# A change to a kernel

A Trainium2 kernel in Tile. Each change is traced through the code before it is run; then its result is given, and at the end why.

## The inputs

From the reference program:

~~~python
D_MODEL = 1024
BATCH = 1
SEQ = 1024
DEPTH = 2
DEC_BATCH = 8
DEC_SEQ = 8
PAST_LEN = 8192
PAGE_SIZE = 128
EPS = 1e-6
N_EVEN = (DEPTH + 1) // 2
N_ODD = DEPTH // 2
D_POOL = D_MODEL // 2
POOL_WINDOWS = (2, 4, 8, 16)
POOL_GROUPS = len(POOL_WINDOWS)
POOL_GC = D_POOL // POOL_GROUPS
POOL_PREV = max(POOL_WINDOWS) - 1
D_CONV = D_MODEL // 2
CONV_W = 3
D_AB_IN = D_POOL + 3 * D_CONV
D_SGU = D_MODEL
SGU_HEADS = 8
SGU_HD = D_SGU // SGU_HEADS
CHUNK = 128
D_FF = 4 * D_MODEL
kernel_name = "hybrid_pool_conv_sgu_decoder_step"
_drawn_inputs = setup_inputs
def setup_inputs(seed: int = 0) -> dict:
    key = jax.random.key(seed)
    ks = jax.random.split(key, 24)
    nrm = lambda k, shape, sc: jax.random.normal(k, shape, jnp.float32) * sc
    gain = lambda k, shape: 1.0 + 0.05 * jax.random.normal(k, shape, jnp.float32)
    return {
        "x_prompt": nrm(ks[0], (BATCH, SEQ, D_MODEL), 1.0),
        "x_sample": nrm(ks[1], (DEC_BATCH, DEC_SEQ, D_MODEL), 1.0),
        "state_pool": nrm(ks[2], (N_EVEN, DEC_BATCH, POOL_PREV, D_POOL), 1.0),
        "state_conv": nrm(ks[3], (N_EVEN, DEC_BATCH, CONV_W - 1, D_CONV), 1.0),
        "g_mix_pre": gain(ks[4], (DEPTH, D_MODEL)),
        "g_mix_post": gain(ks[5], (DEPTH, D_MODEL)),
        "g_ffn_pre": gain(ks[6], (DEPTH, D_MODEL)),
        "g_ffn_post": gain(ks[7], (DEPTH, D_MODEL)),
        "w_in_ab": nrm(ks[8], (N_EVEN, D_MODEL, D_AB_IN), D_MODEL ** -0.5),
        "w_pool_grp": nrm(ks[9], (N_EVEN, POOL_GROUPS, POOL_GC, POOL_GC), POOL_GC ** -0.5),
        "pool_scale": gain(ks[10], (N_EVEN, D_POOL)),
        "conv_w": nrm(ks[11], (N_EVEN, CONV_W, D_CONV), CONV_W ** -0.5),
        "w_out_ab": nrm(ks[12], (N_EVEN, D_POOL + D_CONV, D_MODEL), (D_POOL + D_CONV) ** -0.5),
        "w_uv": nrm(ks[13], (N_ODD, D_MODEL, 2 * D_SGU), D_MODEL ** -0.5),
        "g_v": gain(ks[14], (N_ODD, D_SGU)),
        "w_spatial": nrm(ks[15], (N_ODD, SGU_HEADS, CHUNK, CHUNK), CHUNK ** -0.5),
        "b_spatial": gain(ks[16], (N_ODD, SGU_HEADS, CHUNK)),
        "w_out_c": nrm(ks[17], (N_ODD, D_SGU, D_MODEL), D_SGU ** -0.5),
        "w_up": nrm(ks[18], (DEPTH, D_MODEL, D_FF), D_MODEL ** -0.5),
        "w_down": nrm(ks[19], (DEPTH, D_FF, D_MODEL), D_FF ** -0.5),
    }
def setup_inputs(seed=0):
    import zlib
    import numpy as np
    out = dict(_drawn_inputs(seed))
    spreads = {}
    factors = {}
    for name, (base, spread) in spreads.items():
        noise = np.random.default_rng([zlib.crc32(name.encode()), seed]).standard_normal(out[name].shape)
        drawn = base * np.exp(spread * noise) if base else spread * noise
        out[name] = __import__('jax').numpy.asarray(drawn.astype(out[name].dtype))
    for name, factor in factors.items():
        out[name] = (out[name] * factor).astype(out[name].dtype)
    return out
~~~

## The kernel

This version passes the check below.

~~~python
from collections import deque
from contextlib import ExitStack
import concourse.bass as bass
import concourse.tile as tile
from concourse import mybir
from concourse.masks import make_identity
from concourse._compat import with_exitstack
F32 = mybir.dt.float32
F32R = mybir.dt.float32r
AF = mybir.ActivationFunctionType
ALU = mybir.AluOpType
AX = mybir.AxisListType
P = 128
D = 1024
KT = D // P
EPS = 1e-6
CH = [(0, 384), (384, 384), (768, 320)]
NC = len(CH)
PROMPT2 = 256
NSLOT = 8
E_STEPS = 1
U_STEPS = 7
F_STEPS = 3
WINDOWS = (2, 4, 8, 16)
G_MIX_PRE, G_MIX_POST, G_FFN_PRE, G_FFN_POST, G_V, G_PS, G_CW = 0, 16, 32, 48, 64, 72, 76
class Weights:
    def __init__(self, nc, raw_pool, w_pool):
        self.nc, self.raw_pool, self.w_pool = nc, raw_pool, w_pool
        self.src, self.tiles, self.plan = [], {}, deque()
        self.started = 0
    def add(self, shape, views):
        ids = []
        for v in views:
            ids.append(len(self.src))
            self.src.append((shape, v))
        return ids
    def col(self, w, c0):
        v = w.rearrange("(k p) n -> p k n", p=P)[:, :, c0:c0 + P]
        self.plan.append((4, self.add((4, P), [v[:, 0:4], v[:, 4:8]])))
    def rows(self, w, starts):
        vs = [w[r:r + P, :].rearrange("p (k n) -> p k n", k=KT) for r in starts]
        lo = self.add((4, P), [v[:, 0:4] for v in vs])
        hi = self.add((4, P), [v[:, 4:8] for v in vs])
        for p in zip(lo, hi):
            self.plan.append((4, list(p)))
    def blk(self, w, k0, c0):
        v = w.rearrange("(k p) n -> p k n", p=P)[:, k0:k0 + 4, c0:c0 + 256]
        self.plan.append((2, self.add((2, 256), [v[:, 0:2], v[:, 2:4]])))
    def take(self, k):
        return [self.plan.popleft() for _ in range(k)]
    def prep(self):
        if self.started == len(self.src):
            return
        nc, i = self.nc, self.started
        self.started += 1
        (a, b), v = self.src[i]
        wt = self.w_pool.tile([P, 2, a, b], F32R, name="w", tag="w")
        self.tiles[i] = wt
        raw = self.raw_pool.tile([P, a, b], F32, name="raw", tag="raw")
        nc.sync.dma_start(out=raw, in_=v)
        nc.scalar.copy(out=wt[:, 0], in_=raw)
        nc.vector.tensor_tensor(out=wt[:, 1], in0=raw, in1=wt[:, 0].bitcast(F32), op=ALU.subtract)
    def get(self, piece, k):
        per, ids = piece
        t = self.tiles[ids[k // per]]
        return t[:, 0, k % per, :], t[:, 1, k % per, :]
    def done(self, piece, half=None):
        for s in (0, 1) if half is None else (half,):
            del self.tiles[piece[1][s]]
            self.prep()
@with_exitstack
def decoder_step(ctx: ExitStack, tc: tile.TileContext, I, O):
    nc = tc.nc
    (y_prompt, y_sample, npool_p, npool_s, nconv_p, nconv_s, nv_s) = O
    const = ctx.enter_context(tc.tile_pool(name="const", bufs=1))
    h_pool = ctx.enter_context(tc.tile_pool(name="h", bufs=1))
    a_pool = ctx.enter_context(tc.tile_pool(name="acc", bufs=1))
    x_pool = ctx.enter_context(tc.tile_pool(name="x", bufs=1))
    f_pool = ctx.enter_context(tc.tile_pool(name="f", bufs=3))
    w_pool = ctx.enter_context(tc.tile_pool(name="w", bufs=NSLOT))
    raw_pool = ctx.enter_context(tc.tile_pool(name="raw", bufs=3))
    rb_pool = ctx.enter_context(tc.tile_pool(name="rb", bufs=1))
    mix_pool = ctx.enter_context(tc.tile_pool(name="mix", bufs=1))
    bh_pool = ctx.enter_context(tc.tile_pool(name="bh", bufs=3))
    tmp_pool = ctx.enter_context(tc.tile_pool(name="tmp", bufs=5))
    sm = ctx.enter_context(tc.tile_pool(name="sm", bufs=2))
    ps_pool = ctx.enter_context(tc.tile_pool(name="ps", bufs=6, space=bass.MemoryType.PSUM))
    aux_pool = ctx.enter_context(tc.tile_pool(name="aux", bufs=2, space=bass.MemoryType.PSUM))
    dram = ctx.enter_context(tc.tile_pool(name="dram", bufs=1, space=bass.MemoryType.DRAM))
    W = Weights(nc, raw_pool, w_pool)
    def psum():
        return ps_pool.tile([P, 512], F32, name="ps", tag="ps")
    def aux():
        return aux_pool.tile([P, 512], F32, name="aux", tag="aux")
    def tmp():
        return tmp_pool.tile([P, 384], F32, name="tmp", tag="tmp")
    def fslot(c, dtype=F32R):
        return f_pool.tile([P, 2, CH[c][1]], dtype, name=f"f{c}", tag=f"f{c}")
    bg = deque()
    def pump(k):
        while k > 0 and bg:
            try:
                next(bg[0])
                k -= 1
            except StopIteration:
                bg.popleft()
    def drain():
        while bg:
            pump(1)
    ident = const.tile([P, P], F32, name="ident")
    make_identity(nc, ident)
    fold = const.tile([P, P], F32, name="fold")
    nc.vector.memset(fold, 0.0)
    for a in range(-3, 4):
        nc.gpsimd.affine_select(out=fold, in_=fold, pattern=[[-1, P]], compare_op=ALU.not_equal,
                                fill=1.0 / D, base=32 * a, channel_multiplier=1)
    eps_t = const.tile([P, 1], F32, name="eps_t")
    nc.vector.memset(eps_t, EPS)
    rc = const.tile([P, 4, 16], F32, name="rc")
    for i, w in enumerate(WINDOWS):
        nc.vector.memset(rc[:, i, :], 1.0 / w)
        for t in range(w - 1):
            nc.vector.memset(rc[:, i, t:t + 1], 1.0 / (t + 1))
    stage = [a_pool.tile([P, 3 if c < 2 else 2, D], F32, name=f"st{c}", tag=f"acc{c}") for c in range(NC)]
    stage_s = h_pool.tile([P, D], F32, name="st_s", tag="hl2")
    def staged(c, j):
        return stage_s[0:64] if (c, j) == (2, 2) else stage[c][:, j]
    def load_tokens(c, js=(0, 1, 2)):
        for j in js:
            r = CH[c][0] + j * P
            src = I["x_sample"].rearrange("b t d -> (b t) d") if (c, j) == (2, 2) else I["x_prompt"][0, r:r + P, :]
            nc.sync.dma_start(out=staged(c, j), in_=src)
    warm = const.tile([P, 1], F32, name="warm")
    nc.scalar.activation(out=warm, in_=eps_t, func=AF.Sqrt)
    load_tokens(0, [0])
    gin = tmp_pool.tile([P, P], F32, name="gin", tag="tmp")
    for q, (nm, o, r, v) in enumerate((
        ("g_mix_pre", G_MIX_PRE, 16, "l (k p) -> (l k) p"),
        ("g_mix_post", G_MIX_POST, 16, "l (k p) -> (l k) p"),
        ("g_ffn_pre", G_FFN_PRE, 16, "l (k p) -> (l k) p"),
        ("g_ffn_post", G_FFN_POST, 16, "l (k p) -> (l k) p"),
        ("g_v", G_V, 8, "l (k p) -> (l k) p"),
        ("pool_scale", G_PS, 4, "l (k p) -> (l k) p"),
        ("conv_w", G_CW, 12, "l w (k p) -> (l w k) p"),
    )):
        nc.sync.dma_start(out=gin[o:o + r, :], in_=I[nm].rearrange(v, p=P))
        if q in (2, 5):
            load_tokens(0, [1 + q // 3])
    gp = aux()
    nc.tensor.transpose(gp[:, 0:88], gin[0:88, :], ident[0:88, 0:88])
    gains = const.tile([P, 88], F32, name="gains")
    nc.vector.tensor_copy(out=gains, in_=gp[:, 0:88])
    def gcol(j):
        return gains[:, j:j + 1]
    w_in, w_out = I["w_in_ab"][0], I["w_out_ab"][0]
    U_, X_, B_, C_ = 0, 512, 1024, 1536
    for i in range(4):
        for o in (C_, X_, U_) if i == 0 else (U_, C_, X_):
            W.col(w_in, o + i * P)
        if 0 < i < 3:
            W.rows(w_out, [(i - 1) * P, 512 + (i - 1) * P])
        W.col(w_in, B_ + i * P)
    W.rows(w_out, [2 * P, 512 + 2 * P, 3 * P, 512 + 3 * P])
    FFN_PLAN = [("U", [0, 1, 2, 3]), ("D", [0, 1]), ("U", [4]), ("D", [2, 3])]
    for b in range(2, 14):
        FFN_PLAN += [("U", [2 * b + 1, 2 * b + 2]), ("D", [2 * b, 2 * b + 1])]
    FFN_PLAN += [("U", [29, 30, 31]), ("E", [28, 29, 30, 31])]
    SGU_PLAN = [("U", [0, 1, 2]), ("D", [0, 1]), ("U", [3, 4]), ("D", [2, 3]), ("U", [5, 6, 7]), ("E", [4, 5, 6, 7])]
    def list_plan(plan, wu, wd):
        for kind, ts_ in plan:
            if kind == "U":
                for j in ts_:
                    W.col(wu, j * P)
            else:
                W.rows(wd, [j * P for j in ts_])
    list_plan(FFN_PLAN, I["w_up"][0], I["w_down"][0])
    for cb in range(4):
        for kh in range(2):
            W.blk(I["w_uv"][0], kh * 4, D + cb * 256)
    list_plan(SGU_PLAN, I["w_uv"][0], I["w_out_c"][0])
    list_plan(FFN_PLAN, I["w_up"][1], I["w_down"][1])
    take = W.take
    for _ in range(3):
        W.prep()
    load_tokens(1)
    for _ in range(NSLOT - 3):
        W.prep()
    load_tokens(2)
    def mm3(out, terms):
        last = len(terms) - 1
        for j, (lh, ll, rh, rl) in enumerate(terms):
            nc.tensor.matmul(out, lhsT=lh, rhs=rh, start=(j == 0), stop=False)
            nc.tensor.matmul(out, lhsT=lh, rhs=rl, start=False, stop=False)
            nc.tensor.matmul(out, lhsT=ll, rhs=rh, start=False, stop=(j == last))
    X, H, RB, ACC, VTOK = {}, {}, {}, {}, {}
    def up_unit(p, c):
        n = CH[c][1]
        h = H[c]
        ps = psum()
        mm3(ps[:, 0:n], [W.get(p, k) + (h[0][:, k, :], h[1][:, k, :]) for k in range(KT)])
        return ps[:, 0:n]
    def rsqrt_small(src, n):
        v = sm.tile([P, n], F32, name="v", tag="v")
        y = sm.tile([P, n], F32, name="y", tag="y")
        t = sm.tile([P, n], F32, name="t", tag="t")
        nc.scalar.activation(out=y, in_=src, func=AF.Sqrt, bias=eps_t)
        nc.vector.tensor_scalar(out=v, in0=src, scalar1=EPS, scalar2=None, op0=ALU.add)
        nc.vector.reciprocal(out=y, in_=y)
        nc.vector.tensor_tensor(out=t, in0=v, in1=y, op=ALU.mult)
        nc.vector.tensor_tensor(out=t, in0=t, in1=y, op=ALU.mult)
        nc.vector.tensor_scalar(out=t, in0=t, scalar1=-0.5, scalar2=1.5, op0=ALU.mult, op1=ALU.add)
        nc.vector.tensor_tensor(out=y, in0=t, in1=y, op=ALU.mult)
        return v, y
    def rstat(ss, n, out, vtok=None, rtok=None):
        nb = n // 32
        tr = tmp()
        nc.vector.transpose(out=tr[:, 0:n], in_=ss[:, 0:n])
        red = sm.tile([P, 12], F32, name="red", tag="red")
        nc.vector.reduce_sum(out=red[:, 0:nb], in_=tr[:, 0:n].rearrange("p (b f) -> p b f", f=32), axis=AX.X)
        yield
        ap = aux()
        nc.tensor.matmul(ap[:, 0:nb], lhsT=fold, rhs=red[:, 0:nb], start=True, stop=True)
        v, y = rsqrt_small(ap[:, 0:nb], nb)
        yield
        if out is not None:
            nc.vector.transpose(out=out, in_=y.unsqueeze(2).broadcast_to([P, nb, 32]))
        for dst, src, last in ((vtok, v, 192), (rtok, y, 256)):
            if dst is None:
                continue
            for a in range(4):
                q = slice(32 * a, 32 * a + 32)
                if nb == 12:
                    nc.vector.tensor_copy(out=dst[q, 0:3], in_=src[q, a:12:4])
                else:
                    nc.vector.tensor_copy(out=dst[q, 0:2], in_=src[q, a:8:4])
                    b = last // 32 + a
                    if b < nb:
                        nc.vector.tensor_copy(out=dst[q, 2:3], in_=src[q, b:b + 1])
        yield
    def sq_add(m, src, ss, n):
        if m == 0:
            nc.scalar.activation(out=ss[:, 0:n], in_=src, func=AF.Square)
        else:
            t = tmp()
            nc.scalar.activation(out=t[:, 0:n], in_=src, func=AF.Square)
            nc.gpsimd.tensor_tensor(out=ss[:, 0:n], in0=ss[:, 0:n], in1=t[:, 0:n], op=ALU.add)
    def pre_tile(c, m, g, ss, src=None):
        n, x, h = CH[c][1], X[c][:, m, :], H[c]
        v = x if src is None else src
        nc.scalar.activation(out=h[0][:, m, :], in_=v, func=AF.Copy, scale=gcol(g + m))
        nc.vector.scalar_tensor_tensor(out=h[1][:, m, :], in0=v, scalar=gcol(g + m),
                                       in1=h[0][:, m, :].bitcast(F32), op0=ALU.mult, op1=ALU.subtract)
        if src is not None:
            (nc.scalar.copy if m % 2 else nc.vector.tensor_copy)(out=x, in_=src)
        if ss is not None:
            sq_add(m, x, ss, n)
    xd = [dram.tile([P, KT * n], F32, name=f"xd{c}") for c, (off, n) in enumerate(CH)]
    def pre_end(c, ss, spill, vtok):
        n = CH[c][1]
        if spill:
            nc.scalar.dma_start(out=xd[c], in_=X[c].rearrange("p k n -> p (k n)"))
        RB[c] = rb_pool.tile([P, n], F32, name=f"rb{c}", tag=f"rb{c}")
        if vtok:
            VTOK[c] = const.tile([P, 3], F32, name=f"vtok{c}", tag=f"vt{c}")
        yield from rstat(ss, n, RB[c], VTOK[c] if vtok else None)
    def new_h(c):
        shape = [P, KT, CH[c][1]]
        H[c] = (h_pool.tile(shape, F32R, name=f"hh{c}", tag=f"hh{c}"), h_pool.tile(shape, F32R, name=f"hl{c}", tag=f"hl{c}"))
    def reload_x(c):
        n = CH[c][1]
        X[c] = x_pool.tile([P, KT, n], F32, name=f"x{c}", tag=f"x{c}")
        nc.sync.dma_start(out=X[c].rearrange("p k n -> p (k n)"), in_=xd[c])
    def boundary(c, ss1, gpost, gpre, spill, vtok):
        n, x, acc = CH[c][1], X[c], ACC[c]
        rt = fslot(c, F32)
        rb1, ss2 = rt[:, 0, :], rt[:, 1, :]
        yield from rstat(ss1, n, rb1)
        new_h(c)
        def scale(m):
            eng = nc.gpsimd if m % 2 else nc.vector
            eng.tensor_tensor(out=acc[:, m, :], in0=acc[:, m, :], in1=rb1, op=ALU.mult)
        scale(1)
        scale(0)
        for m in range(KT):
            if m % 2 == 0 and m + 3 < KT:
                scale(m + 3)
            if m % 2 == 1 and m + 1 < KT:
                scale(m + 1)
            nc.vector.scalar_tensor_tensor(out=x[:, m, :], in0=acc[:, m, :], scalar=gcol(gpost + m),
                                           in1=x[:, m, :], op0=ALU.mult, op1=ALU.add)
            pre_tile(c, m, gpre, ss2)
            yield
        yield from pre_end(c, ss2, spill, vtok)
    OT = {}
    def out_tiles(c):
        n, x = CH[c][1], X[c]
        ot = h_pool.tile([P, 3 if c < 2 else 2, D], F32, name=f"ot{c}", tag=f"hl{c}")
        OT[c] = [ot[:, j] for j in range(3 if c < 2 else 2)]
        if c == 2:
            OT[c].append(w_pool.tile([P, D], F32, name="ot_s", tag="w")[0:64])
        for j, o in enumerate(OT[c]):
            r = o.shape[0]
            for g in range(2):
                ps = psum()
                for q in range(4):
                    nc.tensor.transpose(ps[0:r, q * P:(q + 1) * P], x[:, g * 4 + q, j * P:j * P + r], ident)
                nc.scalar.copy(out=o[:, g * 512:(g + 1) * 512], in_=ps[0:r, :])
                yield
    def final(c, ss1, gpost):
        off, n = CH[c]
        acc = ACC[c]
        for m in range(KT):
            nc.scalar.activation(out=acc[:, m, :], in_=acc[:, m, :], func=AF.Copy, scale=gcol(gpost + m))
            yield
        rtok = const.tile([P, 3], F32, name=f"rtok{c}", tag=f"vt{c}")
        yield from rstat(ss1, n, None, None, rtok)
        for j, o in enumerate(OT[c]):
            r = o.shape[0]
            for g in range(2):
                ps = psum()
                for q in range(4):
                    nc.tensor.transpose(ps[0:r, q * P:(q + 1) * P], acc[:, g * 4 + q, j * P:j * P + r], ident)
                oh = o[:, g * 512:(g + 1) * 512]
                nc.vector.scalar_tensor_tensor(out=oh, in0=ps[0:r, :], scalar=rtok[0:r, j:j + 1], in1=oh,
                                               op0=ALU.mult, op1=ALU.add)
                cols = slice(g * 512, (g + 1) * 512)
                if r == P:
                    dst = y_prompt[0, off + j * P:off + (j + 1) * P, cols]
                else:
                    dst = y_sample.rearrange("b t d -> (b t) d")[:, cols]
                nc.sync.dma_start(out=dst, in_=oh)
                yield
    def down_unit(c, ws, fs, first, ss1=None, steps=0):
        n, acc = CH[c][1], ACC[c]
        for m in range(KT):
            ps = psum()
            mm3(ps[:, 0:n], [W.get(p, m) + (f[:, 0, :], f[:, 1, :]) for p, f in zip(ws, fs)])
            if first:
                nc.scalar.copy(out=acc[:, m, :], in_=ps[:, 0:n])
            else:
                nc.vector.tensor_tensor(out=acc[:, m, :], in0=ps[:, 0:n], in1=acc[:, m, :], op=ALU.add)
            if ss1 is not None:
                sq_add(m, acc[:, m, :], ss1, n)
            if c == NC - 1 and m % 4 == 3:
                for p in ws:
                    W.done(p, m // 4)
            pump(steps)
    def split_f(c, src, f=None):
        f = fslot(c) if f is None else f
        nc.scalar.copy(out=f[:, 0, :], in_=src)
        nc.vector.tensor_tensor(out=f[:, 1, :], in0=src, in1=f[:, 0, :].bitcast(F32), op=ALU.subtract)
        return f
    def spare(c, where):
        shape = [P, 2, CH[c][1]]
        if where == "h":
            return h_pool.tile(shape, F32R, name=f"fh{c}", tag=f"hh{c}")
        if c < 2:
            return a_pool.tile(shape, F32R, name=f"fa{c}", tag=f"acc{c + 1}")
        return mix_pool.tile(shape, F32R, name="fm", tag="mixa")
    def new_acc(c):
        ACC[c] = a_pool.tile([P, KT, CH[c][1]], F32, name=f"acc{c}", tag=f"acc{c}")
    def last_block(ws, fs, gpost, gpre, spill=False, vtok=False):
        for c in range(NC):
            ss1 = tmp()
            down_unit(c, ws, [f[c] for f in fs], False, ss1, E_STEPS if gpre is not None else F_STEPS)
            bg.append(boundary(c, ss1, gpost, gpre, spill, vtok) if gpre is not None else final(c, ss1, gpost))
    def up_down(plan, evac, lead_in, gpost, gpre, spill, vtok, before_last=None):
        fs = {}
        for q, (kind, js) in enumerate(plan):
            ws = take(len(js))
            if kind == "U":
                pairs = list(zip(js, ws))
                spared = plan[-2][1][-1]
                if q == 0 and lead_in:
                    order = [(j, w, c) for c in range(NC) for j, w in pairs]
                else:
                    order = [(j, w, c) for j, w in pairs for c in range(NC)]
                for j, w, c in order:
                    f = None
                    if q == 0 and lead_in:
                        if j == 0:
                            while len(bg) > NC - 1 - c:
                                pump(1)
                            f = spare(c, "acc")
                    if j == spared:
                        f = spare(c, "h")
                    fs.setdefault(j, {})[c] = evac(j, c, w, f)
                    if c == NC - 1:
                        W.done(w)
                    pump(U_STEPS)
                if q == 0:
                    drain()
            elif kind == "D":
                first = js[0] == 0
                for c in range(NC):
                    if first:
                        new_acc(c)
                    down_unit(c, ws, [fs[j][c] for j in js], first)
                for j in js:
                    fs.pop(j)
            else:
                if before_last:
                    before_last()
                if gpre is None:
                    for c in range(NC):
                        bg.append(out_tiles(c))
                last_block(ws, [fs.pop(j) for j in js], gpost, gpre, spill, vtok)
    def begin(c):
        off, n = CH[c]
        X[c] = x_pool.tile([P, KT, n], F32, name=f"x{c}", tag=f"x{c}")
        ss = tmp()
        direct = c == 0
        if direct:
            new_h(c)
        def turn(ps, j, m):
            v = staged(c, j)[:, m * P:(m + 1) * P]
            r = v.shape[0]
            nc.tensor.transpose(ps[:, j * P:j * P + r], v, ident[0:r, 0:r])
        if direct:
            pss = [psum() if m < 6 else aux() for m in range(KT)]
            for j in range(3):
                for m in range(KT):
                    turn(pss[m], j, m)
            for m in range(KT):
                pre_tile(c, m, G_MIX_PRE, None, pss[m][:, 0:n])
            for m in range(KT):
                sq_add(m, X[c][:, m, :], ss, n)
        else:
            for m in range(KT):
                ps = aux()
                for j in range(3):
                    turn(ps, j, m)
                (nc.scalar.copy if m % 2 else nc.vector.tensor_copy)(out=X[c][:, m, :], in_=ps[:, 0:n])
                yield
        if not direct:
            new_h(c)
            for m in range(KT):
                pre_tile(c, m, G_MIX_PRE, ss)
                yield
        yield from pre_end(c, ss, True, False)
    for c in range(NC):
        bg.append(begin(c))
    while len(bg) > 2:
        pump(1)
    grp_raw = raw_pool.tile([P, 4, P], F32, name="grp_raw", tag="raw")
    nc.sync.dma_start(out=grp_raw, in_=I["w_pool_grp"][0].rearrange("g c d -> c g d"))
    grp = mix_pool.tile([P, 2, 4, P], F32R, name="grp", tag="mixa")
    nc.scalar.copy(out=grp[:, 0], in_=grp_raw)
    nc.vector.tensor_tensor(out=grp[:, 1], in0=grp_raw, in1=grp[:, 0].bitcast(F32), op=ALU.subtract)
    nc.scalar.dma_start(out=npool_s[0, :, 0:7, :], in_=I["state_pool"][0, :, 8:15, :])
    work = {}
    WU, WSA, WSB, WGC, WZ, WT, WY = 0, 400, 800, 1200, 1584, 1970, 2354
    W2U, W2SA, W2SB, W2GC, W2Z, W2T, W2Y = 0, 336, 672, 1008, 1328, 1650, 1970
    W2S = 2290
    class Work:
        def __init__(self, c):
            n = CH[c][1]
            t = x_pool.tile([P, 3072], F32, name=f"work{c}", tag=f"x{c}")
            o = (WU, WSA, WSB, WGC, WZ, WT, WY) if c < 2 else (W2U, W2SA, W2SB, W2GC, W2Z, W2T, W2Y)
            sizes = (16 + n, 16 + n, 16 + n, n, 2 + n, n, n)
            self.u, self.sa, self.sb, self.gc, self.z, self.t, self.y = [
                t[:, a:a + s] for a, s in zip(o, sizes)]
            if c == 2:
                self.us = t[:, W2S:W2S + 184].rearrange("p (b r) -> p b r", b=8)
                self.ssa = t[:, W2S + 184:W2S + 368].rearrange("p (b r) -> p b r", b=8)
                self.ssb = t[:, W2S + 368:W2S + 552].rearrange("p (b r) -> p b r", b=8)
                self.zs = t[:, W2S + 552:W2S + 632].rearrange("p (b r) -> p b r", b=8)
                self.zl = t[:, W2S + 632:W2S + 664]
    tt, stt, ts = nc.vector.tensor_tensor, nc.vector.scalar_tensor_tensor, nc.vector.tensor_scalar
    def lead(c, i):
        return CH[c][1] if c < 2 else PROMPT2
    def do_gc(i, c, p):
        wk = work[c]
        ps = up_unit(p, c)
        tt(out=wk.gc, in0=ps, in1=RB[c], op=ALU.mult)
    def do_xb(i, c, p):
        wk = work[c]
        n, nl = CH[c][1], lead(c, i)
        ps = up_unit(p, c)
        tt(out=wk.t, in0=ps, in1=RB[c], op=ALU.mult)
        tt(out=wk.z[:, 2:2 + n], in0=wk.t, in1=wk.gc, op=ALU.mult)
        if c == 0:
            nc.vector.memset(wk.z[:, 0:2], 0.0)
        else:
            nc.vector.tensor_copy(out=wk.z[:, 0:2], in_=work[c - 1].z[:, 384:386])
        cw = [gcol(G_CW + 4 * q + i) for q in range(3)]
        def conv(dst, z, s):
            ts(out=dst, in0=z(0), scalar1=cw[0], scalar2=None, op0=ALU.mult)
            stt(out=dst, in0=z(1), scalar=cw[1], in1=dst, op0=ALU.mult, op1=ALU.add)
            stt(out=dst, in0=z(2), scalar=cw[2], in1=dst, op0=ALU.mult, op1=ALU.add)
        if c == 2:
            zn = wk.z[:, 2 + nl:2 + n].rearrange("p (b r) -> p b r", b=8)
            sc = bh_pool.tile([P, P], F32, name="sc", tag="bh")
            nc.sync.dma_start(out=sc[0:16, :], in_=I["state_conv"][0, :, :, i * P:(i + 1) * P])
            ap = aux()
            nc.tensor.transpose(ap[:, 0:16], sc[0:16, :], ident[0:16, 0:16])
            nc.vector.tensor_copy(out=wk.zs[:, :, 0:2], in_=ap[:, 0:16].rearrange("p (b r) -> p b r", b=8))
            nc.vector.tensor_copy(out=wk.zs[:, :, 2:10], in_=zn)
            nc.vector.memset(wk.zl, 0.0)
            nc.vector.tensor_copy(out=wk.zl[:, 0:2], in_=wk.z[:, nl:nl + 2])
            nc.vector.tensor_copy(out=wk.zl[:, 2:18].rearrange("p (b r) -> p b r", b=8), in_=wk.zs[:, :, 8:10])
        conv(wk.t[:, 0:nl], lambda q: wk.z[:, q:q + nl], nl)
        if c == 2:
            conv(wk.t[:, nl:n].rearrange("p (b r) -> p b r", b=8), lambda q: wk.zs[:, :, q:q + 8], 64)
            ap = aux()
            nc.tensor.transpose(ap[0:32, 0:P], wk.zl, ident)
            zo = tmp()
            nc.vector.tensor_copy(out=zo[0:32, 0:P], in_=ap[0:32, 0:P])
            nc.scalar.dma_start(out=nconv_p[0, 0, :, i * P:(i + 1) * P], in_=zo[0:2, 0:P])
            nc.scalar.dma_start(out=nconv_s[0, :, :, i * P:(i + 1) * P], in_=zo[2:18, 0:P])
    def do_u(i, c, p):
        wk = work[c]
        n, nl, w = CH[c][1], lead(c, i), WINDOWS[i]
        ps = up_unit(p, c)
        tt(out=wk.u[:, 16:16 + n], in0=ps, in1=RB[c], op=ALU.mult)
        if c == 0:
            nc.vector.memset(wk.u[:, 0:16], 0.0)
        else:
            nc.vector.tensor_copy(out=wk.u[:, 0:16], in_=work[c - 1].u[:, 384:400])
        if c == 2:
            sp = bh_pool.tile([P, P], F32, name="sp", tag="bh")
            nc.sync.dma_start(out=sp[0:120, :],
                              in_=I["state_pool"].rearrange("a b r d -> (a b r) d")[:, i * P:(i + 1) * P])
            ap = aux()
            nc.tensor.transpose(ap[:, 0:120], sp[0:120, :], ident[0:120, 0:120])
            nc.vector.tensor_copy(out=wk.us[:, :, 0:15], in_=ap[:, 0:120].rearrange("p (b r) -> p b r", b=8))
            nc.vector.tensor_copy(out=wk.us[:, :, 15:23],
                                  in_=wk.u[:, 16 + nl:16 + n].rearrange("p (b r) -> p b r", b=8))
        def sums(src, bufs, at, total):
            cur, step, q = src, 1, 0
            while step < w:
                dst = bufs[q]
                a = 2 * step - 1
                tt(out=at(dst, a, total), in0=at(cur, a, total), in1=at(cur, a - step, total - step), op=ALU.add)
                cur, step, q = dst, step * 2, 1 - q
            return cur, bufs[q]
        flat = lambda v, a, b: v[:, a:b]
        cube = lambda v, a, b: v[:, :, a:b]
        s, d = sums(wk.u, (wk.sa, wk.sb), flat, 16 + nl)
        a0 = 0
        if c == 0:
            a0 = 16
            tt(out=d[:, 0:16], in0=s[:, 16:32], in1=rc[:, i, :], op=ALU.mult)
            tt(out=d[:, 0:16], in0=d[:, 0:16], in1=wk.u[:, 16:32], op=ALU.subtract)
        stt(out=d[:, a0:nl], in0=s[:, 16 + a0:16 + nl], scalar=1.0 / w, in1=wk.u[:, 16 + a0:16 + nl],
            op0=ALU.mult, op1=ALU.subtract)
        if c == 2:
            s2, _ = sums(wk.us, (wk.ssa, wk.ssb), cube, 23)
            stt(out=d[:, nl:n].rearrange("p (b r) -> p b r", b=8), in0=s2[:, :, 15:23], scalar=1.0 / w,
                in1=wk.us[:, :, 15:23], op0=ALU.mult, op1=ALU.subtract)
            ap = aux()
            nc.tensor.transpose(ap[:, 0:P], wk.u[:, 16 + 192:16 + 320], ident)
            uo = tmp()
            nc.scalar.copy(out=uo[:, 0:P], in_=ap[:, 0:P])
            nc.scalar.dma_start(out=npool_p[0, 0, :, i * P:(i + 1) * P], in_=uo[49:64, 0:P])
            nc.scalar.dma_start(out=npool_s[0, :, 7:15, i * P:(i + 1) * P], in_=uo[64:128, 0:P])
        return split_f(c, d[:, 0:n])
    def do_grp(i, c, f):
        n = CH[c][1]
        ps = psum()[:, 0:n]
        mm3(ps, [(grp[:, 0, i, :], grp[:, 1, i, :], f[:, 0, :], f[:, 1, :])])
        ya = fslot(c)
        nc.scalar.activation(out=ya[:, 0, :], in_=ps, func=AF.Copy, scale=gcol(G_PS + i))
        stt(out=ya[:, 1, :], in0=ps, scalar=gcol(G_PS + i), in1=ya[:, 0, :].bitcast(F32),
            op0=ALU.mult, op1=ALU.subtract)
        return ya
    def do_gb(i, c, p, f=None):
        wk = work[c]
        ps = up_unit(p, c)
        tt(out=wk.y, in0=ps, in1=RB[c], op=ALU.mult)
        tt(out=wk.y, in0=wk.y, in1=wk.t, op=ALU.mult)
        return split_f(c, wk.y, f)
    ya, yb, df = {}, {}, {}
    ws = take(4)
    for c in range(NC):
        while len(bg) > NC - 1 - c:
            pump(1)
        work[c] = Work(c)
        do_gc(0, c, ws[0])
        pump(U_STEPS)
        do_xb(0, c, ws[1])
        pump(U_STEPS)
        df.setdefault(0, {})[c] = do_u(0, c, ws[2])
        pump(U_STEPS)
        yb.setdefault(0, {})[c] = do_gb(0, c, ws[3])
        pump(U_STEPS)
    for p in ws:
        W.done(p)
    drain()
    for c in range(NC):
        ya.setdefault(0, {})[c] = do_grp(0, c, df[0][c])
        new_acc(c)
    for i in range(1, 4):
        ws = take(3)
        for c in range(NC):
            work[c] = Work(c)
            df.setdefault(i, {})[c] = do_u(i, c, ws[0])
        W.done(ws[0])
        for fn, w in ((do_gc, ws[1]), (do_xb, ws[2])):
            for c in range(NC):
                fn(i, c, w)
            W.done(w)
        if i < 3:
            ws = take(2)
            for c in range(NC):
                down_unit(c, ws, [ya[i - 1][c], yb[i - 1][c]], i == 1)
        for c in range(NC):
            ya.setdefault(i, {})[c] = do_grp(i, c, df[i][c])
        w = take(1)[0]
        for c in range(NC):
            yb.setdefault(i, {})[c] = do_gb(i, c, w, spare(c, "h") if i == 3 else None)
        W.done(w)
    for c in range(NC):
        reload_x(c)
    last_block(take(4), [ya[2], yb[2], ya[3], yb[3]], G_MIX_POST, G_FFN_PRE)
    def ffn(layer, gpre, spill, vtok):
        def evac(j, c, p, f):
            n = CH[c][1]
            ps = up_unit(p, c)
            t = tmp()[:, 0:n]
            stt(out=t, in0=ps, scalar=0.0, in1=RB[c], op0=ALU.max, op1=ALU.mult)
            nc.scalar.activation(out=t, in_=t, func=AF.Square)
            return split_f(c, t, f)
        up_down(FFN_PLAN, evac, True, G_FFN_POST + 8 * layer, gpre, spill, vtok)
    ffn(0, G_MIX_PRE + 8, True, True)
    V, VSS = {}, {}
    def v_unit(cb, c, j, ws):
        t0 = j * P if not (c == 2 and j == 2) else 192
        h = H[c]
        ps = psum()[:, 0:256]
        terms = []
        for q, p in enumerate(ws):
            for k in range(4):
                kk = q * 4 + k
                terms.append((h[0][:, kk, t0:t0 + P], h[1][:, kk, t0:t0 + P]) + W.get(p, k))
        mm3(ps, terms)
        nc.vector.tensor_copy(out=V[c][:, j, cb * 256:(cb + 1) * 256], in_=ps)
        sq = tmp()
        nc.scalar.activation(out=sq[:, 0:256], in_=ps, func=AF.Square, accum_out=VSS[c][:, j, cb:cb + 1])
    def v_norm(c):
        ss = sm.tile([P, 3], F32, name="vss", tag="vss")
        nc.vector.reduce_sum(out=ss, in_=VSS[c], axis=AX.X)
        ve = sm.tile([P, 3], F32, name="ve", tag="ve")
        ts(out=ve, in0=VTOK[c], scalar1=EPS, scalar2=-EPS, op0=ALU.mult, op1=ALU.add)
        ts(out=ss, in0=ss, scalar1=1.0 / D, scalar2=None, op0=ALU.mult)
        tt(out=ss, in0=ss, in1=ve, op=ALU.add)
        _, rv = rsqrt_small(ss, 3)
        for j in range(3):
            ts(out=V[c][:, j, :], in0=V[c][:, j, :], scalar1=rv[:, j:j + 1], scalar2=None, op0=ALU.mult)
        if c == 2:
            for g in range(2):
                gv = fslot(0, F32).rearrange("p a n -> p (a n)")[:, 0:512]
                nc.sync.dma_start(out=gv, in_=I["g_v"][:, g * 512:(g + 1) * 512].broadcast_to([P, 512]))
                o = fslot(1, F32).rearrange("p a n -> p (a n)")[:, 0:512]
                tt(out=o[64:128, :], in0=V[c][64:128, 2, g * 512:(g + 1) * 512], in1=gv[64:128, :], op=ALU.mult)
                nc.scalar.dma_start(out=nv_s[0].rearrange("b t d -> (b t) d")[:, g * 512:(g + 1) * 512],
                                    in_=o[64:128, :])
    ws = take(4)
    for c in range(NC):
        while len(bg) > NC - 1 - c:
            pump(1)
        V[c] = x_pool.tile([P, 3, D], F32, name=f"v{c}", tag=f"x{c}")
        VSS[c] = const.tile([P, 3, 4], F32, name=f"vss{c}")
        for cb in range(2):
            for j in range(3):
                v_unit(cb, c, j, ws[2 * cb:2 * cb + 2])
                pump(4)
            if c == NC - 1:
                W.done(ws[2 * cb])
                W.done(ws[2 * cb + 1])
    drain()
    wT = mix_pool.tile([P, 8, P], F32, name="wT", tag="mixa")
    for g in range(2):
        r = raw_pool.tile([P, 4, P], F32, name="sp_raw", tag="raw")
        nc.sync.dma_start(out=r, in_=I["w_spatial"][0, g * 4:(g + 1) * 4].rearrange("h t s -> t h s"))
        nc.gpsimd.affine_select(out=r, in_=r, pattern=[[0, 4], [-1, P]], compare_op=ALU.is_ge,
                                fill=0.0, base=0, channel_multiplier=1)
        ap = aux()
        for q in range(4):
            nc.tensor.transpose(ap[:, q * P:(q + 1) * P], r[:, q, :], ident)
        nc.vector.tensor_copy(out=wT[:, g * 4:(g + 1) * 4, :], in_=ap.rearrange("p (h t) -> p h t", h=4))
    sel = bh_pool.tile([P, P], F32, name="sel", tag="bh")
    nc.vector.memset(sel[0:8, :], 0.0)
    for a in range(8):
        nc.gpsimd.affine_select(out=sel[0:8, :], in_=sel[0:8, :], pattern=[[-1, P]], compare_op=ALU.not_equal,
                                fill=1.0, base=64 + 8 * a, channel_multiplier=1)
    mk = bh_pool.tile([P, P], F32, name="mk", tag="bh")
    nc.vector.memset(mk[:, 0:8], 1.0)
    nc.gpsimd.affine_select(out=mk[:, 0:8], in_=mk[:, 0:8], pattern=[[-8, 8]], compare_op=ALU.is_ge,
                            fill=0.0, base=-64, channel_multiplier=1)
    nc.gpsimd.affine_select(out=mk[:, 0:8], in_=mk[:, 0:8], pattern=[[8, 8]], compare_op=ALU.is_ge,
                            fill=0.0, base=64 + 7, channel_multiplier=-1)
    blk = mix_pool.tile([P, 8, 8, 8], F32, name="blk", tag="mixb")
    ap = aux()
    nc.tensor.matmul(ap[:, 0:64].rearrange("p (h t) -> p h t", h=8), lhsT=sel[0:8, :], rhs=wT[0:8, :, 0:8],
                     start=True, stop=True)
    tt(out=blk, in0=ap[:, 0:64].rearrange("p (h t) -> p h t", h=8).unsqueeze(2).broadcast_to([P, 8, 8, 8]),
       in1=mk[:, 0:8].unsqueeze(1).unsqueeze(3).broadcast_to([P, 8, 8, 8]), op=ALU.mult)
    for cb in (2, 3):
        ws = take(2)
        for c in range(NC):
            for j in range(3):
                v_unit(cb, c, j, ws)
            if cb == 3:
                v_norm(c)
        for p in ws:
            W.done(p)
    bh = {}
    def sgu(hd, c, p, f):
        n = CH[c][1]
        if c == 0:
            bh[hd] = bh_pool.tile([P, P], F32, name="bh", tag="bh")
            nc.sync.dma_start(out=bh[hd], in_=I["b_spatial"][0, hd:hd + 1, :].broadcast_to([P, P]))
        ps = up_unit(p, c)
        ap = aux()
        cols = slice(hd * P, (hd + 1) * P)
        full = 3 if c < 2 else 2
        for j in range(full):
            nc.tensor.matmul(ap[:, j * P:(j + 1) * P], lhsT=V[c][:, j, cols], rhs=wT[:, hd, :], start=True, stop=True)
        if c == 2:
            nc.tensor.matmul(ap[:, 256:320], lhsT=V[c][:, 2, cols], rhs=blk[:, hd].rearrange("p b t -> p (b t)"),
                             start=True, stop=True)
        sv = tmp()[:, 0:n]
        nl = full * P
        stt(out=sv[:, 0:nl].rearrange("p (j t) -> p j t", t=P), in0=ap[:, 0:nl].rearrange("p (j t) -> p j t", t=P),
            scalar=gcol(G_V + hd), in1=bh[hd].unsqueeze(1).broadcast_to([P, full, P]), op0=ALU.mult, op1=ALU.add)
        if c == 2:
            stt(out=sv[:, 256:320].rearrange("p (b t) -> p b t", t=8),
                in0=ap[:, 256:320].rearrange("p (b t) -> p b t", t=8), scalar=gcol(G_V + hd),
                in1=bh[hd][:, 0:8].unsqueeze(1).broadcast_to([P, 8, 8]), op0=ALU.mult, op1=ALU.add)
        t = tmp()[:, 0:n]
        tt(out=t, in0=ps, in1=RB[c], op=ALU.mult)
        tt(out=t, in0=t, in1=sv, op=ALU.mult)
        return split_f(c, t, f)
    def back():
        for c in range(NC):
            reload_x(c)
    up_down(SGU_PLAN, sgu, False, G_MIX_POST + 8, G_FFN_PRE + 8, False, False, back)
    ffn(1, None, False, False)
    drain()
    assert not W.plan
_INS = ['x_prompt', 'x_sample', 'state_pool', 'state_conv', 'g_mix_pre', 'g_mix_post', 'g_ffn_pre', 'g_ffn_post',
        'w_in_ab', 'w_pool_grp', 'pool_scale', 'conv_w', 'w_out_ab', 'w_uv', 'g_v', 'w_spatial', 'b_spatial',
        'w_out_c', 'w_up', 'w_down']
_OUTS = [((1, 1024, 1024), 'float32'), ((8, 8, 1024), 'float32'), ((1, 1, 15, 512), 'float32'),
         ((1, 8, 15, 512), 'float32'), ((1, 1, 2, 512), 'float32'), ((1, 8, 2, 512), 'float32'),
         ((1, 8, 8, 1024), 'float32')]
def kernel(**inputs):
    import numpy as _np
    import concourse.bacc as _bacc
    import concourse.tile as _tile
    from concourse import mybir as _mybir
    from concourse.bass_utils import run_bass_kernel_spmd as _run
    nc = _bacc.Bacc("TRN2", target_bir_lowering=False, num_devices=1, dynamic_dma_scratch_size=512)
    arrays, ins, outs = {}, {}, []
    for name in _INS:
        a = _np.ascontiguousarray(inputs[name])
        arrays[f"in_{name}_dram"] = a
        ins[name] = nc.dram_tensor(f"in_{name}_dram", a.shape, _mybir.dt.from_np(a.dtype), kind="ExternalInput").ap()
    for i, (shape, dtype) in enumerate(_OUTS):
        dt = _mybir.dt.from_np(_np.dtype(dtype))
        outs.append(nc.dram_tensor(f"out_{i}_dram", shape, dt, kind="ExternalOutput").ap())
    with _tile.TileContext(nc) as tc:
        decoder_step(tc, ins, outs)
    r = _run(nc, [arrays], core_ids=[0])
    return tuple(r.results[0][f"out_{i}_dram"] for i in range(len(_OUTS)))
~~~

## The check

Each version is built for the chip and then run in the instruction-level simulator with its race detector on. The run must end, and the outputs must be finite and agree with the reference within bounds. A version can fail by a data race, a semaphore race, a deadlock, NaN or inf, wrong values, a read of memory that it has not written, or a refusal by the build. The simulator fills memory that was never written with NaN and refuses most reads of bytes that still belong to an earlier tile. Tile gives a tile its slot at its first write; tiles of one tag take their slots in the order in which the code first writes them, while other ready work may be reordered; a deadlock over slots is found when the kernel is built. The race detector takes semaphore waits and drains, with what follows from them, as order. Queue order serves between TensorE's matmuls and transposes, except in the row-tile case below; on another engine it does not order a compute instruction's write after an earlier compute instruction's read, whatever the distance. It also counts as data races, when nothing orders them, two engines on one PSUM bank and 32-partition quadrant, reads included; two matmuls from different row tiles of one tiling mode into one bank and quadrant; and two Pool instructions in which different Q7 cores both read or both write the same 16 partitions, the cores being counted from each operand's start partition. A wait on an engine's compute instruction covers its earlier compute instructions. Most reads of SBUF or PSUM bytes last written under another tensor's name are refused, padding included.

## Change 1, to the kernel above

~~~diff
--- before.py
+++ after.py
@@ -19,8 +19,10 @@
 PROMPT2 = 256
 NSLOT = 8
 E_STEPS = 1
+FOLD_GAP = 3
 U_STEPS = 7
 F_STEPS = 3
+G_STEPS = 3
 WINDOWS = (2, 4, 8, 16)
 G_MIX_PRE, G_MIX_POST, G_FFN_PRE, G_FFN_POST, G_V, G_PS, G_CW = 0, 16, 32, 48, 64, 72, 76
 class Weights:
@@ -46,6 +48,9 @@
     def blk(self, w, k0, c0):
         v = w.rearrange("(k p) n -> p k n", p=P)[:, k0:k0 + 4, c0:c0 + 256]
         self.plan.append((2, self.add((2, 256), [v[:, 0:2], v[:, 2:4]])))
+    def down(self, w, k0, nk, m):
+        v = w.rearrange("(k p) n -> p k n", p=P)[:, k0:k0 + nk, m * P:(m + 1) * P]
+        self.plan.append((4, self.add((4, P), [v[:, q:q + 4] for q in range(0, nk, 4)])))
     def take(self, k):
         return [self.plan.popleft() for _ in range(k)]
     def prep(self):
@@ -65,7 +70,7 @@
         t = self.tiles[ids[k // per]]
         return t[:, 0, k % per, :], t[:, 1, k % per, :]
     def done(self, piece, half=None):
-        for s in (0, 1) if half is None else (half,):
+        for s in range(len(piece[1])) if half is None else (half,):
             del self.tiles[piece[1][s]]
             self.prep()
 @with_exitstack
@@ -161,10 +166,9 @@
             W.rows(w_out, [(i - 1) * P, 512 + (i - 1) * P])
         W.col(w_in, B_ + i * P)
     W.rows(w_out, [2 * P, 512 + 2 * P, 3 * P, 512 + 3 * P])
-    FFN_PLAN = [("U", [0, 1, 2, 3]), ("D", [0, 1]), ("U", [4]), ("D", [2, 3])]
-    for b in range(2, 14):
-        FFN_PLAN += [("U", [2 * b + 1, 2 * b + 2]), ("D", [2 * b, 2 * b + 1])]
-    FFN_PLAN += [("U", [29, 30, 31]), ("E", [28, 29, 30, 31])]
+    UNITS = ["x", "hh", "hl", "x", "hh", "x", "hh", "hl"]
+    GROUPS = [[0], [1, 2], [3], [4], [5], [6, 7]]
+    NFF = 32
     SGU_PLAN = [("U", [0, 1, 2]), ("D", [0, 1]), ("U", [3, 4]), ("D", [2, 3]), ("U", [5, 6, 7]), ("E", [4, 5, 6, 7])]
     def list_plan(plan, wu, wd):
         for kind, ts_ in plan:
@@ -173,12 +177,19 @@
                     W.col(wu, j * P)
             else:
                 W.rows(wd, [j * P for j in ts_])
-    list_plan(FFN_PLAN, I["w_up"][0], I["w_down"][0])
+    def list_ffn(wu, wd):
+        for j in range(NFF):
+            W.col(wu, j * P)
+        for g in GROUPS:
+            for _ in range(NC if g is GROUPS[-1] else 1):
+                for m in range(KT):
+                    W.down(wd, 4 * g[0], 4 * len(g), m)
+    list_ffn(I["w_up"][0], I["w_down"][0])
     for cb in range(4):
         for kh in range(2):
             W.blk(I["w_uv"][0], kh * 4, D + cb * 256)
     list_plan(SGU_PLAN, I["w_uv"][0], I["w_out_c"][0])
-    list_plan(FFN_PLAN, I["w_up"][1], I["w_down"][1])
+    list_ffn(I["w_up"][1], I["w_down"][1])
     take = W.take
     for _ in range(3):
         W.prep()
@@ -193,6 +204,13 @@
             nc.tensor.matmul(out, lhsT=lh, rhs=rl, start=False, stop=False)
             nc.tensor.matmul(out, lhsT=ll, rhs=rh, start=False, stop=(j == last))
     X, H, RB, ACC, VTOK = {}, {}, {}, {}, {}
+    READY = {}
+    def until_ready(c):
+        while len(bg) > NC - c or not READY.get(c):
+            pump(1)
+    def until_normed(c):
+        while len(bg) > NC - 1 - c:
+            pump(1)
     def up_unit(p, c):
         n = CH[c][1]
         h = H[c]
@@ -217,7 +235,8 @@
         nc.vector.transpose(out=tr[:, 0:n], in_=ss[:, 0:n])
         red = sm.tile([P, 12], F32, name="red", tag="red")
         nc.vector.reduce_sum(out=red[:, 0:nb], in_=tr[:, 0:n].rearrange("p (b f) -> p b f", f=32), axis=AX.X)
-        yield
+        for _ in range(FOLD_GAP):
+            yield
         ap = aux()
         nc.tensor.matmul(ap[:, 0:nb], lhsT=fold, rhs=red[:, 0:nb], start=True, stop=True)
         v, y = rsqrt_small(ap[:, 0:nb], nb)
@@ -257,6 +276,7 @@
     xd = [dram.tile([P, KT * n], F32, name=f"xd{c}") for c, (off, n) in enumerate(CH)]
     def pre_end(c, ss, spill, vtok):
         n = CH[c][1]
+        READY[c] = True
         if spill:
             nc.scalar.dma_start(out=xd[c], in_=X[c].rearrange("p k n -> p (k n)"))
         RB[c] = rb_pool.tile([P, n], F32, name=f"rb{c}", tag=f"rb{c}")
@@ -271,6 +291,7 @@
         X[c] = x_pool.tile([P, KT, n], F32, name=f"x{c}", tag=f"x{c}")
         nc.sync.dma_start(out=X[c].rearrange("p k n -> p (k n)"), in_=xd[c])
     def boundary(c, ss1, gpost, gpre, spill, vtok):
+        READY[c] = False
         n, x, acc = CH[c][1], X[c], ACC[c]
         rt = fslot(c, F32)
         rb1, ss2 = rt[:, 0, :], rt[:, 1, :]
@@ -359,6 +380,7 @@
         return mix_pool.tile(shape, F32R, name="fm", tag="mixa")
     def new_acc(c):
         ACC[c] = a_pool.tile([P, KT, CH[c][1]], F32, name=f"acc{c}", tag=f"acc{c}")
+    fd = [dram.tile([P, NFF, n], F32, name=f"fd{c}") for c, (off, n) in enumerate(CH)]
     def last_block(ws, fs, gpost, gpre, spill=False, vtok=False):
         for c in range(NC):
             ss1 = tmp()
@@ -469,9 +491,11 @@
     tt, stt, ts = nc.vector.tensor_tensor, nc.vector.scalar_tensor_tensor, nc.vector.tensor_scalar
     def lead(c, i):
         return CH[c][1] if c < 2 else PROMPT2
-    def do_gc(i, c, p):
+    def do_gc(i, c, p, normed=True):
         wk = work[c]
         ps = up_unit(p, c)
+        if not normed:
+            until_normed(c)
         tt(out=wk.gc, in0=ps, in1=RB[c], op=ALU.mult)
     def do_xb(i, c, p):
         wk = work[c]
@@ -573,10 +597,9 @@
     ya, yb, df = {}, {}, {}
     ws = take(4)
     for c in range(NC):
-        while len(bg) > NC - 1 - c:
-            pump(1)
+        until_ready(c)
         work[c] = Work(c)
-        do_gc(0, c, ws[0])
+        do_gc(0, c, ws[0], False)
         pump(U_STEPS)
         do_xb(0, c, ws[1])
         pump(U_STEPS)
@@ -612,16 +635,93 @@
         W.done(w)
     for c in range(NC):
         reload_x(c)
-    last_block(take(4), [ya[2], yb[2], ya[3], yb[3]], G_MIX_POST, G_FFN_PRE)
+    last_block(take(4), [ya[2], yb[2], ya[3], yb[3]], G_MIX_POST, G_FFN_PRE, True)
     def ffn(layer, gpre, spill, vtok):
-        def evac(j, c, p, f):
+        gpost = G_FFN_POST + 8 * layer
+        st = {}
+        def hidden(j, c, ps):
             n = CH[c][1]
-            ps = up_unit(p, c)
             t = tmp()[:, 0:n]
             stt(out=t, in0=ps, scalar=0.0, in1=RB[c], op0=ALU.max, op1=ALU.mult)
-            nc.scalar.activation(out=t, in_=t, func=AF.Square)
-            return split_f(c, t, f)
-        up_down(FFN_PLAN, evac, True, G_FFN_POST + 8 * layer, gpre, spill, vtok)
+            nc.scalar.activation(out=st[c][:, j % KT, :], in_=t, func=AF.Square)
+            if j % 2:
+                nc.scalar.dma_start(out=fd[c][:, j - 1:j + 1, :], in_=st[c][:, (j - 1) % KT:j % KT + 1, :])
+        lead = take(4)
+        for c in range(NC):
+            until_ready(c)
+            for j, w in enumerate(lead):
+                ps = up_unit(w, c)
+                if j == 0:
+                    until_normed(c)
+                    st[c] = a_pool.tile([P, KT, CH[c][1]], F32, name=f"fs{c}", tag=f"acc{c}")
+                hidden(j, c, ps)
+                if c == NC - 1:
+                    W.done(w)
+                pump(U_STEPS)
+        drain()
+        F = {}
+        def load(u):
+            for c in range(NC):
+                n = CH[c][1]
+                pool = x_pool if UNITS[u] == "x" else h_pool
+                F[u, c] = pool.tile([P, 4, 2, n], F32R, name=f"F{u}_{c}", tag=f"{UNITS[u]}{c}")
+                for q in (0, 2):
+                    nc.gpsimd.dma_start(out=F[u, c][:, q:q + 2, 1, :].bitcast(F32),
+                                        in_=fd[c][:, 4 * u + q:4 * u + q + 2, :])
+        def split(u, c):
+            f = F[u, c]
+            nc.scalar.copy(out=f[:, :, 0, :], in_=f[:, :, 1, :].bitcast(F32))
+            tt(out=f[:, :, 1, :], in0=f[:, :, 1, :].bitcast(F32), in1=f[:, :, 0, :].bitcast(F32), op=ALU.subtract)
+        for j in range(4, NFF):
+            w = take(1)[0]
+            for c in range(NC):
+                hidden(j, c, up_unit(w, c))
+            W.done(w)
+            if j == 8:
+                load(0)
+            if j in (12, 14, 16):
+                split(0, (j - 12) // 2)
+        def products(g, w, m, c):
+            n = CH[c][1]
+            ps = psum()[:, 0:n]
+            mm3(ps, [W.get(w, 4 * i + q) + (F[u, c][:, q, 0, :], F[u, c][:, q, 1, :])
+                     for i, u in enumerate(GROUPS[g]) for q in range(4)])
+            acc = ACC[c]
+            if g == 0:
+                nc.scalar.copy(out=acc[:, m, :], in_=ps)
+            else:
+                tt(out=acc[:, m, :], in0=ps, in1=acc[:, m, :], op=ALU.add)
+        for g in range(len(GROUPS) - 1):
+            for u in GROUPS[g + 1]:
+                load(u)
+            todo = [(u, c) for u in GROUPS[g + 1] for c in range(NC)]
+            for m in range(KT):
+                w = take(1)[0]
+                for c in range(NC):
+                    if g == 0 and m == 0:
+                        new_acc(c)
+                    products(g, w, m, c)
+                W.done(w)
+                left = KT - 1 - m
+                while todo and len(todo) > 2 * left:
+                    split(*todo.pop(0))
+            for u in GROUPS[g]:
+                for c in range(NC):
+                    del F[u, c]
+        for c in range(NC):
+            reload_x(c)
+        if gpre is None:
+            for c in range(NC):
+                bg.append(out_tiles(c))
+        for c in range(NC):
+            n, ss1 = CH[c][1], tmp()
+            for m in range(KT):
+                w = take(1)[0]
+                products(len(GROUPS) - 1, w, m, c)
+                W.done(w)
+                sq_add(m, ACC[c][:, m, :], ss1, n)
+                pump(G_STEPS)
+            bg.append(boundary(c, ss1, gpost, gpre, spill, vtok) if gpre is not None else final(c, ss1, gpost))
     ffn(0, G_MIX_PRE + 8, True, True)
     V, VSS = {}, {}
     def v_unit(cb, c, j, ws):
@@ -657,8 +757,7 @@
                                     in_=o[64:128, :])
     ws = take(4)
     for c in range(NC):
-        while len(bg) > NC - 1 - c:
-            pump(1)
+        until_ready(c)
         V[c] = x_pool.tile([P, 3, D], F32, name=f"v{c}", tag=f"x{c}")
         VSS[c] = const.tile([P, 3, 4], F32, name=f"vss{c}")
         for cb in range(2):
@@ -735,7 +834,7 @@
     def back():
         for c in range(NC):
             reload_x(c)
-    up_down(SGU_PLAN, sgu, False, G_MIX_POST + 8, G_FFN_PRE + 8, False, False, back)
+    up_down(SGU_PLAN, sgu, False, G_MIX_POST + 8, G_FFN_PRE + 8, True, False, back)
     ffn(1, None, False, False)
     drain()
     assert not W.plan
~~~

### Trace

**Step 1. Hunks in order.**
- Constants: `FOLD_GAP = 3` and `G_STEPS = 3` are added.
- `Weights.down`: pieces of one or two tiles of shape (4, P). `done` now loops over `len(piece[1])`.
- `FFN_PLAN` is replaced by `UNITS`, `GROUPS`, `NFF` and `list_ffn`.
- `READY`, `until_ready` and `until_normed` are new. `rstat` yields three times before its `aux` matmul.
- `pre_end` sets `READY[c] = True`; `boundary` sets it False.
- `fd`: DRAM tiles [P, 32, n].
- `do_gc(..., False)` delays its wait on `RB`. The first mix loop and the V loop use `until_ready`.
- Spilling to `xd` is turned on for both mix blocks.
- `ffn` is rewritten: `fs{c}` on tag `acc{c}`, and `F[u, c]` on tags `x{c}`, `hh{c}`, `hl{c}`. The last group's products run per token block, with `pump(G_STEPS)` after each.

**Step 2. Weight order and indices.** `list_ffn` adds 32 columns, then 8 pieces per group, and 3 × 8 for the last group. The code takes 4 + 28 columns, 8 pieces for each of five groups, and 8 for each of three `c` in the last. These agree. For group [1, 2], `down` covers k = 4..11 in two tiles. `W.get(w, 4 * i + q)` with per = 4 picks tile i, row q, matching unit u = 1 + i. For [6, 7] the start is 24 with two tiles, covering k = 24..31. `take(4)` of columns needs 8 weight tiles, equal to `NSLOT`, and each is retired at c = 2 in order.

**Step 3. Can `READY` be stale?** Before ffn(0), `boundary(0)` is queued after block 0 and pumped during block 1, so it has set False by then. When a generator ends, `pump` pops it without lowering `k` and at once calls `next` on the new front, so `boundary(1)` is started before the loop test is seen again. `until_ready(1)` therefore sees False until `pre_end(1)` runs. The True and the spill DMA sit in the same step, with no yield between. H[c] is complete there. The question closes.

**Step 4. Delayed `RB`.** `do_gc` holds one `ps` slot across `until_normed`, which pumps whatever is left of `rstat`. That generator and the `begin` and `boundary` generators use `aux`, not `ps`. `RB[c]` is assigned in `pre_end` before its first yield, and its transpose write is emitted before `until_normed` returns. The first write of `Work` comes after the spill read of X. In `ffn`, `st[c]` is created after `until_normed(c)`, when `boundary(c)` has emitted its last read of `acc`.

**Step 5. Staging through DRAM.** At j = 1, rows 0:2 of `fd` are written from `st[:, 0:2]`; at j = 31, rows 30:32 from `st[:, 6:8]`. `load(0)` at j = 8 reads rows 0..3, written at j = 1 and 3. `load(1)` and later come after j = 31. These are tiles, so RAW and WAR on `fd` and on the eight-row ring carry dependencies and semaphores. The pool DMA has float32 on both sides, hence no cast. `split` copies plane 1 to plane 0 and then subtracts in place; both planes are written before the matmuls. An `F` tile takes 4·2·n·4 bytes: 12288 at n = 384, which is the size of `X` or `acc`. The shared tags do not grow.

**Step 6. `F` tags through the groups.** Unit 0 in `x` follows the spilled X. g = 0 loads 1 (`hh`) and 2 (`hl`), after the last `up_unit`. g = 1 loads 3 (`x`), whose predecessor 0 was read for the last time in g = 0. g = 2 loads 4 (`hh`), after unit 1. g = 3 loads 5 (`x`), after 3. g = 4 loads 6 (`hh`, after 4) and 7 (`hl`, after 2). `split` pops for a three-entry list: one at m = 6, two at m = 7, before the group that reads them. `reload_x` waits for unit 5, all of whose readers are already issued. Nothing here waits on a later instruction.

**Step 7. Last group, layer 0.** `boundary(0)` is appended after all eight products of c = 0. Its `new_h(0)` takes `hh0` and `hl0`, held by units 6 and 7, whose readers precede it. This order is sound.

**Step 8. Last group, layer 1.** Here `gpre is None`, so before the products:
`for c in range(NC): bg.append(out_tiles(c))`.
`out_tiles` has `ot = h_pool.tile(..., name=f"ot{c}", tag=f"hl{c}")` in a pool with `bufs=1`. `UNITS[7]` is `"hl"`, so `F[7, 0]` occupies `hl0`. Can ot0 be written before `F[7, 0]` is finished?

Trace for c = 0:
- m = 0: product P0 takes a `ps`; `pump(3)` emits steps o1, o2, o3 of `out_tiles(0)`. Each makes a `ps`, does four transposes, then `nc.scalar.copy(out=o[...], in_=ps[...])`.
- The first copy is the first write of ot0. It needs slot `hl0`, released only after every accessor of `F[7, 0]`, which includes P1..P7.
- m = 1: P1, then o4, o5, o6.
- m = 2: P2 asks for a `ps`.

**Step 9. Can P2..P7 still run and free `hl0`?** The `ps` pool has `bufs=6`. P0 and P1 are evacuated by VectorE adds into `acc` and give their slots back. o1..o6 keep theirs, because their only readers are the six copies into ot0. Slots of tag `ps` are first written in code order: P0, o1, o2, o3, P1, o4, o5, o6, P2. Before P2 can take one, o1..o6 have taken all six. P2 waits for a copy from o1..o6; those copies wait for `hl0`; `hl0` waits for P2 through P7 to read `F[7, 0]`. Reordering other ready work does not open this ring, since tag order puts the six transposed tiles ahead of P2.

**Step 10. Does anything escape the ring?** The transposes read `x[:, ...]` from `reload_x`, which is independent and ready, so they do fill the banks. `aux` is a separate pool. In the former plan the last block's operands sat in `f` slots or, for the spared one, in `hh`, leaving `hl` free for ot; unit 7 now removes that. `ot_s` on tag `w` comes later and is not needed for the ring.

**Step 11. Weighing.** The `hl{c}` collision in `ffn(1, None, ...)` is certain on every schedule and appears while slots are assigned in the build. No space, operand or index fault was found ahead of it, and ordering through DRAM closes on tile dependencies. The forecast is a slot deadlock found when the kernel is built, between `ot0`, `F[7, 0]` and the six `ps` slots.

Verdict before the run: it deadlocks (chance of passing: 4 in 100).

### Result

The version deadlocked.

~~~text
DeadlockException: Deadlock detected!
Tile ot0_18967 (needed by I-18973, InstTensorCopy from kernel.py::328) is waiting for a slot of tag 'hl0' of pool 'h' (bufs=1); all of that tag's slots are held by F7_0_18526.
Tile ps_19043 (needed by I-19044, InstMatmult from kernel.py::203) is waiting for a slot of tag 'ps' (without tag= or offset=, a tile's tag is its name) of pool 'ps' (bufs=6); all of that tag's slots are held by ps_18968, ps_18974, ps_18980, ps_19025, ps_19031, ps_19037.
Tile w_19069 (needed by I-19072, InstTensorCopy from kernel.py::66) is waiting for a slot of tag 'w' (without tag= or offset=, a tile's tag is its name) of pool 'w' (bufs=8); all of that tag's slots are held by w_18765, w_18812, w_18863, w_18914, w_18956, w_18961, w_19012, w_19017.
Tile raw_19133 (needed by I-19134, InstDMACopy from kernel.py::65) is waiting for a slot of tag 'raw' (without tag= or offset=, a tile's tag is its name) of pool 'raw' (bufs=3); all of that tag's slots are held by raw_19070, raw_19075, raw_19128.
If the tiles on a line above must be live at the same time, raise bufs= for their tag or give some of them another tag.
  line 862, in kernel: with _tile.TileContext(nc) as tc:
~~~

## Trying a fix

Steps 8 and 9 found it: `ot0_18967` waits on `hl0`, held by `F7_0_18526`; `ps_19043` is P2, and the six held `ps` tiles are o1 to o6. The fix tried here queues `out_tiles(c)` only after all products of its own block.

~~~diff
--- before.py
+++ after.py
@@ -711,7 +711,4 @@
         for c in range(NC):
             reload_x(c)
-        if gpre is None:
-            for c in range(NC):
-                bg.append(out_tiles(c))
         for c in range(NC):
             n, ss1 = CH[c][1], tmp()
@@ -722,4 +719,6 @@
                 sq_add(m, ACC[c][:, m, :], ss1, n)
                 pump(G_STEPS)
+            if gpre is None:
+                bg.append(out_tiles(c))
             bg.append(boundary(c, ss1, gpost, gpre, spill, vtok) if gpre is not None else final(c, ss1, gpost))
     ffn(0, G_MIX_PRE + 8, True, True)
~~~

Each `out_tiles(c)` now follows the eighth product of block c, so every reader of `F[7, c]` is emitted before `ot{c}` is written, and `final(c)` still comes after `out_tiles(c)`. For c = 2 all weight loads have been emitted by then, so `ot_s` blocks no later `w` tile. No tile is added. At most two `ss1` tiles overlap among five `tmp` slots. The remaining risk is a race or value fault that the build deadlock hid. Chance of passing: 84 in 100.

The patched version passed the check.

The pass confirms that queueing `out_tiles(c)` after the products of its own block removes the slot ring, and that the version so patched meets every part of the check. It was not run on a chip. The patch cures the fault and keeps the change. It gives up the overlap of `out_tiles(c)` with the products of its own block and of the blocks before it. Keeping unit 7 out of `hl` would also break the ring.

## Why change 1 failed

The rule comes from the stated check: a tile needs a free slot at its first write, and tiles of one tag are first written in code order. A background step may therefore write a `bufs=1` tag only once the last reader of its holder no longer waits behind the step's own PSUM tiles. In the original kernel the operands of the last block sat in `f` slots and `hh`, which left `hl` free.

On a chip. The build stops while the instructions are being ordered, so no program exists and nothing reaches a chip.

The trace in hindsight. The forecast was right, and by the real cause. Steps 8 and 9 decided it.

Step 4 is false where it says that "the `begin` and `boundary` generators use `aux`, not `ps`". `begin(0)` has `psum() if m < 6 else aux()`, so it takes six `ps` and two `aux` tiles. This does no damage here, since `while len(bg) > 2` finishes `begin(0)` before the first `do_gc`.

Steps 2, 5, 6 and 7 recount correctly. The failing version never ran, so its result did not test the ordering through `fd` or the `READY` flags. The patched version leaves both as they were, and it passed.

To carry over. When a change gives a pool tag a new long-lived holder, list every background generator that writes the same `bufs=1` tag and can be pumped before the holder's last reader. Then count how many PSUM slots its steps hold in all when each later product, up to that last reader, asks for one.
